# A change to a kernel

A Trainium2 kernel in raw Bass. Each change is traced through the code before it is run; then its result is given, and at the end why.

## The inputs

From the reference program:

~~~python
D_MODEL = 1024
BATCH = 1
SEQ = 1024
DEPTH = 1
CHUNK = 64
HEAD_DIM = 64
PLE_DIM = 256
EPS = 1e-6
A_HEADS = 8
A_KV_HEADS = 2
A_GROUP = A_HEADS // A_KV_HEADS
A_WINDOW = 128
A_BAND_CHUNKS = A_WINDOW // CHUNK
A_WIDTH = A_HEADS * HEAD_DIM
A_QKV = (A_HEADS + 2 * A_KV_HEADS) * HEAD_DIM
B_HEADS = 16
B_HEAD_DIM = 64
B_WIDTH = B_HEADS * B_HEAD_DIM
B_GROUPS = 2
B_STATE = 128
B_CONV = 4
B_XBC = B_WIDTH + 2 * B_GROUPS * B_STATE
B_IN = B_WIDTH + B_XBC + B_HEADS
C_HEADS = 8
C_WIDTH = C_HEADS * HEAD_DIM
C_LEFT_CHUNKS = 8
C_BAND_CHUNKS = C_LEFT_CHUNKS + 1
C_REL_FUTURE = CHUNK - 1
C_REL_PAST = 256
C_REL_SIZE = C_REL_FUTURE + C_REL_PAST + 1
C_QKV = 3 * C_WIDTH
MIX_WIDTH = A_WIDTH + B_WIDTH + C_WIDTH
IN_WIDTH = A_QKV + B_IN + C_QKV
PEER_HEADS = 8
PEER_KEYS = 128
PEER_EXPERTS = PEER_KEYS * PEER_KEYS
PEER_KEY_DIM = 256
PEER_TOPK = 16
PEER_TOKEN_BLOCK = 128
kernel_name = "hybrid_stream_swa_ssd_chunkrel_peer"
~~~

The reference program's inputs, by name, type and shape:

~~~text
x: float32 [1, 1024, 1024]
p: float32 [1, 1, 1024, 256]
mix_norm: float32 [1, 1024]
w_in: float32 [1, 1024, 4880]
a_q_norm: float32 [1, 64]
a_k_norm: float32 [1, 64]
a_sinks: float32 [1, 8]
a_out_norm: float32 [1, 512]
b_conv_w: float32 [1, 4, 1536]
b_conv_b: float32 [1, 1536]
b_dt_bias: float32 [1, 16]
b_a_log: float32 [1, 16]
b_d: float32 [1, 16]
b_out_norm: float32 [1, 1024]
c_q_norm: float32 [1, 64]
c_k_norm: float32 [1, 64]
c_rel_bias: float32 [1, 8, 320]
c_out_norm: float32 [1, 512]
w_out: float32 [1, 2048, 1024]
ffn_norm: float32 [1, 1024]
peer_w_query: float32 [1, 1024, 2048]
peer_sub_keys: float32 [1, 8, 2, 128, 128]
peer_u: float32 [1, 16384, 1024]
peer_v: float32 [1, 16384, 1024]
ple_norm: float32 [1, 1024]
ple_w_gate: float32 [1, 1024, 1024]
ple_w_proj: float32 [1, 256, 1024]
~~~

## The kernel

This version passes the check below. Parts that the changes do not touch are left out, as marked.

~~~python
from contextlib import ExitStack
import numpy as np
import concourse.bass as bass
from concourse import mybir
F32 = mybir.dt.float32
U32 = mybir.dt.uint32
ALU = mybir.AluOpType
ACT = mybir.ActivationFunctionType
AX = mybir.AxisListType
P = 128
SEQ, D = 1024, 1024
TILES = SEQ // P
# ... lines 13 to 16 left out
A_HEADS, A_KV = 8, 2
A_WIDTH, A_QKV = 512, 768
A_PAIRS = A_HEADS // 2
# ... lines 20 to 30 left out
PH, PK, PKD, TOPK = 8, 128, 256, 16
KK = PH * TOPK
GT = 2
GROUPS = TILES // GT
NG = GT * P
RW, UNIT, WCH = 3, 512, 4
RU, RV, Q = 7, 9, 4
STEPS = P // Q
MORE_U, MORE_V = 4, 4
KEPT = 2
GROW_U, GROW_V = 735, 693
# ... lines 42 to 44 left out
SEG_PARTS = 4
# ... lines 46 to 48 left out
LAST = TILES - 1
QUERY_UNITS = 4
LATER = dict(PE=0, ACT=0, DVE=0, SP=0)
PROJECTED = ("aq", "ck", "cq", "cv")
U_AKV, U_P, U_X, U_Z, U_O, U_Q, UNITS = 0, 1, 9, 15, 19, 27, 35
KEPT_BLOCKS = (U_O + 4, U_O + 5, U_O + 6, U_O + 7, U_Q + 1)
CONSTS = dict(mix_gain=DCH, out_gain=16, ple_gain=DCH, qk_gain=4, sink=A_HEADS, rows=3 * B_HEADS, taps=XCH * B_CONV, conv_bias=XCH,
# ... lines 56 to 63 left out
def blend(*lists):
    at = [((i + 0.5) / len(steps), n, i) for n, steps in enumerate(lists) for i in range(len(steps))]
    return [lists[n][i] for _, n, i in sorted(at)]
def half_of(half):
    return slice(half * 512, (half + 1) * 512)
def tiles_of(g):
    return range(g * GT, g * GT + GT)
def c_items(g, half):
    return [(half * 4 + i, t) for i in range(4) for t in tiles_of(g)]
def c_keys(t):
    return range(max(0, t - C_BAND + 1), t + 1)
def c_units(g, half):
    units = [[]]
    for n, (_, t) in enumerate(c_items(g, half)):
        for k in c_keys(t):
            if len(units[-1]) == 4 or (units[-1] and n - units[-1][0][0] > 1):
                units.append([])
            units[-1].append((n, k))
    return units
def a_steps(g):
    pairs = [(t, p) for t in tiles_of(g) for p in range(A_PAIRS)]
    out = [("a_s", *pairs[0]), ("a_s", *pairs[1]), ("a_t", *pairs[0])]
# ... lines 86 to 91 stand in the diff
        if i + 1 < len(pairs):
            out.append(("a_t", *pairs[i + 1]))
    return out
def project(g, unit):
    return [("p", g, unit, half) for half in range(2)]
def projected_steps(g):
# ... lines 98 to 106 stand in the diff
        items, units = c_items(g, half), c_units(g, half)
        out += [("c_s", g, half, 0), ("c_s", g, half, 1)]
        ahead = 2
        for u, parts in enumerate(units):
            out.append(("c_u", g, half, u))
            for n, k in parts:
                if k == items[n][1] and ahead < len(items):
                    out.append(("c_s", g, half, ahead))
                    ahead += 1
            if u:
                out.append(("c_v", g, half, u - 1))
# ... lines 118 to 128 stand in the diff
def scan_steps(t):
    halves = lambda kind: [(kind, t, c) for c in range(B_GROUPS)]
    sums = [("b_seg", t)] if t < GT else [("b_seg", t, i) for i in range(SEG_PARTS)]
    return sums + halves("b_turn") + [("b_cb", t)] + halves("b_off") + halves("b_diag") + halves("b_state")
def o_order(g):
    if g:
        return [(c, part) for c in range(2) for part in range(4)]
    return [(c, first + i) for first in (0, 2) for c in range(2) for i in range(2)]
# ... lines 137 to 142 left out
def query_steps(g, units):
    out = []
    for u in units:
        if g and u == 0:
            first, second = ([("p1", t, u, half) for half in range(2)] for t in tiles_of(g))
            out += turned_norm(g * GT) + first[:1] + turned_norm(g * GT + 1) + second[:1] + [("hold", g * GT)] + first[1:] + second[1:]
        else:
            out += project(g, f"q{u}")
# ... lines 151 to 158 stand in the diff
    first, second = (scan_steps(t) for t in tiles_of(g))
    gates = [("z_gate", t) for t in tiles_of(g)]
    turned = [[("y_t", "b", t, half) for half in range(2)] for t in tiles_of(g)]
    mixed = [("y_t", which, t, 0) for which in "ac" for t in tiles_of(g)]
    if g == 0:
        beside = blend([[step] for step in c[2:]], [silu + z[1:2], first[:1] + z[2:3]])
        out += bias + c[:2] + z[:1] + [step for steps in beside for step in steps] + [("y_n", g)] + z[3:] + mixed
        out += first[1:4] + second[:1] + first[4:6] + o[:1] + first[6:] + [("z_silu", g)] + gates[:1]
        out += second[1:4] + [("b_n", 0, 1)] + second[4:6] + o[1:2] + second[6:] + gates[1:] + [("b_n", 1, 1)]
        out += turned[0] + own_o(0) + [("n2", 0, 1)]
    else:
        out += silu + bias + c + [("y_n", g)] + z + first[:SEG_PARTS] + mixed + first[SEG_PARTS:] + second + [("z_silu", g)] + gates + [("b_n", g * GT, GT)]
        out += o[:2] + turned[0] + turned[1] + o[2:]
        for t in tiles_of(g):
# ... lines 173 to 184 left out
    out += own_o(1, (1, 1), (0, 2)) + second[:1] + own_o(1, (0, 3)) + second[1:]
    return out + second_keys[:1] + own_o(1, (1, 2)) + second_keys[1:] + [("g_exp", 1)]
def second_tile():
    first, first_keys = query_of(1, 0)
    second, second_keys = query_of(1, 1)
    return [own_o(1, (1, 3)), [("n2", 1, 1)] + turned_norm(1) + first, first_keys[:1] + second[:1] + first_keys[1:],
            second[1:], second_keys]
def through_hbm(t):
# ... lines 193 to 199 stand in the diff
    t, h, s = n // KK, n // TOPK % PH, n % TOPK
    out = [("slot", n)]
    k = n // TOPK + 2
    if 2 <= k < TILES * PH and 2 <= s <= 12 and s % 2 == 0:
# ... lines 204 to 210 stand in the diff
    if t < LAST and h == 6 and s == 8 and through_hbm(t + 1):
        out.append(("un_in", t + 1))
    if n < SEQ and n % PART == PART - 1:
        out.append(("gelu", n // PART))
    if t < LAST and h == PH - 1 and s == TOPK - 1:
        out.append(("un", t + 1))
    if PART < n <= SEQ + 1 and n % PART == 1:
        out.append(("weigh", n // PART - 1))
    done = n - P - BEHIND
    if done % P == 0 and done >= 0:
        out.append(("add", done // P))
    row = n + 3 - BEHIND
    if 0 <= row < SEQ and row % (EDGE * Q) == 0:
        out.append(("spread", row // (EDGE * Q)))
# ... lines 225 to 239 left out
def beside_slots():
    todo = {}
    def put(n, step):
        todo.setdefault(n, []).append(step)
# ... lines 244 to 249 left out
    for g, (begin, end) in zip(range(1, GROUPS), FRONT_SPANS):
        steps = front_steps(g) + query_steps(g, range(QUERY_UNITS))
        cost = np.cumsum([PACE.get(st[0], 0.2) for st in steps])
        n, first, last = begin, slot_time(begin), slot_time(end)
# ... lines 254 to 258 left out
    for m in range(TILES * PARTS):
# ... lines 260 to 267 left out
def whole_program(later):
    out, todo = before_slots(), beside_slots()
    for n in range(SLOTS):
        out += slot_steps(n) + todo.get(n - later, [])
# ... lines 272 to 279 left out
class Bank:
    def __init__(self, place, before, waits, begin, done):
        self.place, self.n, self.waits, self.begin, self.done = place, before, waits, begin, done
class BankPlan:
    def __init__(self):
        self.filled, self.copied, self.banks, self.used = {}, {}, {}, {}
        self.last, self.held, self.turn = {}, {}, 0
    def take(self, key, pool, width, copies, counted=True, hold=False):
        free = [b for b in pool if b not in self.held.values()]
        places = [(b,) for b in free] if width == 1 else [(b, b + 1) for b in free if b % 2 == 0 and b + 1 in free]
        place = min(places, key=lambda banks: (max(self.used.get(b, -1) for b in banks), banks))
        name = "b" + "".join(str(b) for b in place)
        waits = sorted({self.last[b] for b in place if b in self.last})
        begin = self.copied.get(name, 0)
        self.banks[key] = Bank(name, self.filled.get(name, 0), waits, begin, begin + copies)
        self.filled[name] = self.filled.get(name, 0) + counted
        self.copied[name] = begin + copies
        self.turn += 1
        for b in place:
            self.last[b] = (name, begin + copies)
            self.used[b] = self.turn
            if hold:
                self.held[key, b] = b
    def release(self, key):
        for held in [h for h in self.held if h[0] == key]:
            self.turn += 1
            self.used[self.held.pop(held)] = self.turn
def plan_banks():
    plan = BankPlan()
    copies_of = dict(akv=3, aq=2, ck=2, cq=2, cv=1)
    singles = dict(n1_t=1, a_k=GT, a_turn=1, c_turn=1, a_t=1, c_u=1, x=3, z=1, dt=1, b_turn=2, b_cb=2, b_off=1, b_diag=1,
# ... lines 311 to 316 left out
    for n, step in order:
        kind, *at = step
        vacated = vacated or step == ("n1", 1) or kind == "p1"
# ... lines 320 to 326 left out
        elif kind == "p":
            g, unit, half = at
            for lt in range(GT):
                if half == 0 or unit == "akv":
                    plan.take(("p", g, unit, lt), pool, 1, copies_of.get(unit, 1), hold=True)
# ... lines 332 to 334 left out
        elif kind == "zh":
            g, u, half = at
            for t in tiles_of(g):
                if half == 0:
                    plan.take(("z", t, u), pool, 1, 1, hold=True)
            for t in tiles_of(g):
# ... lines 341 to 356 left out
        elif kind in ("a_s", "c_s"):
            plan.take(step, pool, 2, 2 if kind == "a_s" else 1)
        elif kind == "b_seg" and at[0] >= GT:
            plan.take(step, pool, 1, 1)
        elif kind == "cs":
            plan.take(step, pool, 1, 4 if at[0] else 5)
        elif kind == "a_v" and at[1] == 0:
            plan.take(("a_out", at[0]), pool, 1, 1, counted=False, hold=True)
        elif kind == "a_o":
            plan.release(("a_out", at[0]))
        elif kind == "c_v" and at[2] == 0:
# ... lines 368 to 370 left out
        elif kind in ("g_mm", "g_ple") and at[1] == 0:
            plan.take((kind, at[0]), pool, 2, 1, hold=(kind == "g_ple" and at[0] == LAST))
        elif kind in singles:
            t = at[1] if kind == "y_t" else at[0]
            plan.take(step, pool, 1, 4 if kind in ("n1_t", "y_t", "g_t") and by_scalar(kind, t) else singles[kind])
# ... lines 376 to 386 left out
class Trunk:
    def __init__(self, nc, ctx, io):
# ... lines 389 to 392 left out
        self.bank = plan.banks
        program = whole_program(0)
        self.sq_no = {at: n for n, at in enumerate((g, unit, lt) for g in range(GROUPS) for unit in ("akv", "aq", "ck", "cq") for lt in range(GT))}
        self.pv_no = ordinals(program, "a_v", "c_v")
        self.root_no = ordinals(program, "root")
        self.half_no = {st: n for n, st in enumerate(st for st in program if (st[0] == "p" and st[3] == 0) or (st[0] in ("p1", "o1") and frees_block(*st)) or (st[0] == "o" and st[3] < 3) or (st[0] == "zh" and st[3] == 0))}
        self.ps = ctx.enter_context(nc.psum_tensor("ps", [P, 8, 512], F32))
# ... lines 400 to 427 left out
        self.cs = sb("cs", [P, HB])
# ... lines 429 to 495 left out
        self.rs = sb("rs", [P, TILES])
        self.spread = sb("spread", [P, 32 + 2 * EDGE * Q * 32])
        self.wT = sb("wT", [P, PART])
        self.scores = sb("scores", [P, 2, PH, 2 * PK])
# ... lines 500 to 521 left out
        self.after = dram("after", (SEQ, D))
# ... lines 523 to 535 left out
        for g in range(GROUPS):
            t = g * GT + GT - 1
            ends = ([("p", g, "akv", 1)] + [("p", g, unit, half) for unit in PROJECTED for half in range(2)]
# ... lines 539 to 541 left out
            for i, step in enumerate(ends):
                if g * UNITS + i in self.turn_of:
                    self.block_end.setdefault(step, []).append(self.turn_of[g * UNITS + i])
        sem = lambda name: ctx.enter_context(nc.semaphore(name))
        used = sorted({b.place for b in self.bank.values()})
        self.filled = {p: sem(f"filled_{p}") for p in used}
# ... lines 548 to 556 left out
        (self.consts_in, self.row_in, self.tile_here, self.tile_held, self.h_out, self.scores_taken, self.consts_made, self.a_dist, self.ext_made,
# ... lines 558 to 561 left out
         self.raw_full, self.conv_full, self.silu_full, self.dt_soft, self.dt_exp, self.dt_done, self.dtA_full, self.tables_full,
# ... lines 563 to 566 left out
         self.stored) = (sem(name) for name in (
# ... lines 568 to 572 left out
            "raw_full conv_full silu_full dt_soft dt_exp dt_done dtA_full tables_full "
# ... lines 574 to 578 left out
    def const_parts(self):
        at, parts = 0, []
        for n in CONSTS.values():
            parts.append(self.consts[:, at:at + n])
            at += n
        return parts
    def u_slot(self, n):
        if n < GROW_U:
            return self.u_ring[:, n % RU, :], self.u_in[n % RU], n // RU * 16 + 16
        turn, slot = divmod(n - GROW_U, RU + MORE_U)
        if slot < MORE_U:
            return self.u_more[slot], self.u_in[RU + slot], turn * 16 + 16
        return self.u_ring[:, slot - MORE_U, :], self.u_in[slot - MORE_U], (GROW_U // RU + turn) * 16 + 16
# ... lines 592 to 610 left out
    def v_slot(self, n):
        if n < GROW_V:
            return self.v_ring[:, n % RV, :], self.v_in[n % RV], n // RV * 16 + 16
        turn, slot = divmod(n - GROW_V, RV + MORE_V)
        if slot < MORE_V:
            return self.v_more[:, slot, :], self.v_in[RV + slot], turn * 16 + 16
        return self.v_ring[:, slot - MORE_V, :], self.v_in[slot - MORE_V], (GROW_V // RV + turn) * 16 + 16
def sync_program(nc, sp, k, io):
# ... lines 619 to 622 left out
    def filled(key):
        b = k.bank[key]
        sp.wait_ge(k.filled[b.place], b.n + 1)
# ... lines 626 to 628 left out
    def load_block(turn):
        u = k.in_ring[turn]
        if turn >= RW:
            end = next(step for step, turns in k.block_end.items() if turn - RW in turns)
# ... lines 633 to 644 left out
        sp.dma_start(k.block(u), k.block_src(u)).then_inc(k.w_in[turn % RW], 16)
# ... lines 646 to 651 left out
    def begin():
# ... lines 653 to 673 left out
    def before_out(g):
        if g:
            copied(("y_t", "b", g * GT + GT - 1, 1))
        else:
            filled(("c_s", 0, 1, 4 * GT - 1))
        for lt in range(GT):
# ... lines 680 to 683 left out
    def keep_tiles(g):
        for t in filter(through_hbm, tiles_of(g)):
            sp.wait_ge(k.un_full, t + 1)
            sp.dma_start(rows(k.stream, t), k.h_of(t)).then_inc(k.h_out, 16)
        if g + 1 < GROUPS:
            for lt in range(GT):
                filled(("o", g, 1, lt))
            for t in tiles_of(g + 1):
# ... lines 692 to 704 left out
        for lt in range(GT):
# ... lines 706 to 722 left out
        for half in range(2):
            sp.wait_ge(k.g_done, t + 1 + half)
            sp.dma_start(rows(k.out, t)[:, half_of(half)], k.hg[:, t % 2, half_of(half)]).then_inc(k.stored, 16)
    begin()
    for step in whole_program(LATER["SP"]):
        kind, *at = step
        if step == ("p", 0, "aq", 1):
            keep_bias_rows()
        elif step == ("p", 0, "ck", 1):
# ... lines 732 to 734 left out
        elif kind == "c_bias":
            g, i = at
            copied(("a_s", g * GT + GT - 1, A_PAIRS - 1))
            sp.wait_ge(k.skew_cut, 16 * 2 * C_HEADS)
            load_c_bias(g, i)
        elif kind == "c_s":
# ... lines 741 to 745 left out
        elif step == ("cs", 0):
# ... lines 747 to 779 left out
        for turn in k.block_end.get(step, ()):
            if turn + RW < len(k.in_ring):
                load_block(turn + RW)
    sp.wait_ge(k.stored, 16 * (TILES + 1))
# ... lines 784 to 804 left out
        for lt in range(GT):
# ... lines 806 to 817 left out
        row, here, _ = k.u_slot(n)
# ... lines 819 to 830 left out
        row, here, _ = k.v_slot(n)
# ... lines 832 to 839 left out
def scalar_program(nc, act, k):
    chain = Chain(act, k.act_link)
    act_fn = nc.scalar.activation
    def filled(key):
        b = k.bank[key]
        act.wait_ge(k.filled[b.place], b.n + 1)
        return b, k.place[b.place], k.copied[b.place]
# ... lines 847 to 849 left out
    def root(mean, width):
        return act_fn(mean, mean, ACT.Sqrt, bias=k.eps[:, 0:1], scale=1.0 / width)
    def n1(g):
        if g >= 2:
            act.wait_ge(k.tile_held, g - 1)
            act.wait_ge(k.h_out, 16 * (g - 1))
        if g == 0:
            chain.link(act_fn(k.ms[:, 0:1], k.eps[:], ACT.Sqrt, bias=k.eps[:, 0:1], scale=1.0))
        for lt in range(GT):
            act.wait_ge(k.x_here[lt], 16 * (g + 1))
# ... lines 860 to 865 stand in the diff
    def a_bias(g):
        if g == 0:
            act.wait_ge(k.a_dist, 2)
        else:
            b = k.bank["q_s", g * GT - 1, QUERY_UNITS - 1]
            act.wait_ge(k.filled[b.place], b.n + 1)
        act.wait_ge(k.xn_full, GT * (g + 1))
        for i in range(A_HEADS):
# ... lines 874 to 880 left out
    def project(g, unit, half):
        if half == 0:
            return
        for lt, t in enumerate(tiles_of(g)):
            _, ps, copied_ = filled(("p", g, unit, lt))
            if unit == "akv":
# ... lines 887 to 889 left out
            elif unit == "aq":
# ... lines 891 to 895 left out
            elif unit in ("ck", "cq"):
# ... lines 897 to 904 left out
    def head_roots(g, kind):
        last = k.sq_no[g, "aq" if kind == "a" else kind, GT - 1]
        act.wait_ge(k.sq_sum, last + 1)
        at, n = dict(a=(0, 20), ck=(20, 16), cq=(36, 16))[kind]
        root(k.hm[:, at:at + n], HD).then_inc(k.rooted, 1)
    def gains():
        act.wait_ge(k.qk_ready, 2)
    def a_k(g):
        if g == 0:
            gains()
        _, ps, copied_ = filled(("a_k", g))
        for lt, t in enumerate(tiles_of(g)):
            act_fn(k.kT_a[:, t % 3, :], ps[:, lt * P:(lt + 1) * P], ACT.Copy, scale=k.qk_gain[:, 1:2]).then_inc(copied_, 1)
    def a_turn(t):
        _, ps, copied_ = filled(("a_turn", t))
        lt = t % GT
        act_fn(k.qT_a[:, :, lt * P:(lt + 1) * P], ps.rearrange("p (a n) -> p a n", n=P), ACT.Copy, scale=k.qk_gain[:, 0:1]).then_inc(copied_, 1)
    def c_turn(t, kind):
        _, ps, copied_ = filled(("c_turn", t, kind))
        lt = t % GT
        dst, gain = ((k.kT_c[:, :, t % 6, :], k.qk_gain[:, 3:4]) if kind == "ck" else
                     (k.qT_c[:, :, lt * P:(lt + 1) * P], k.qk_gain[:, 2:3]))
        act_fn(dst, ps.rearrange("p (a n) -> p a n", n=P), ACT.Copy, scale=gain).then_inc(copied_, 1)
    def a_s(t, p):
        o, lt = t * A_PAIRS + p, t % GT
        n = min(t + 1, 2) * P
        copied(("a_s", t, p))
        for side in range(2):
            i = p + 4 * side
            part = k.a_logits[:, o % 2, side, 0:n]
            act_fn(part, part, ACT.Exp, bias=k.a_neg[:, lt, i:i + 1], scale=-1.0, accum_out=k.a_sum[:, lt, i:i + 1]).then_inc(k.a_p_full, 1)
# ... lines 936 to 942 stand in the diff
    def c_s(g, half, n):
        i, t = c_items(g, half)[n]
        o, lt = (g * 2 + half) * 8 + n, t % GT
        copied(("c_s", g, half, n))
        part = k.c_logits[:, o % 2, 0:len(c_keys(t)) * P]
        act_fn(part, part, ACT.Exp, bias=k.c_neg[:, lt, i:i + 1], scale=-1.0, accum_out=k.c_sum[:, lt, i:i + 1]).then_inc(k.c_p_full, 1)
    def x_copy(g, c):
        _, ps, copied_ = filled(("x", g, c))
# ... lines 951 to 966 left out
    def dt_soft(g):
# ... lines 968 to 970 left out
        act.wait_ge(k.dt_soft, g + 1)
        chain.link(act_fn(k.soft[:, 1, :], k.soft[:, 1, :], ACT.Exp, scale=-1.0))
        act_fn(k.soft[:, 1, :], k.soft[:, 1, :], ACT.Ln, bias=1.0).then_inc(k.dt_exp, 1)
    def cs(g):
        b, ps, copied_ = filled(("cs", g))
        n = GT * B_HEADS
        act_fn(k.cs[:], ps[:, 0:n], ACT.Copy).then_inc(copied_, 1)
# ... lines 978 to 984 left out
        _, ps, copied_ = filled(("z", t, u))
        act_fn(k.z_of(t // GT)[:, t % GT, u * UNIT:(u + 1) * UNIT], ps, ACT.Copy).then_inc(copied_, 1)
    def y_n(g):
# ... lines 988 to 994 left out
        root(k.ms[:, 2:6], 512).then_inc(k.yn_root, 1)
# ... lines 996 to 998 left out
    def b_seg_part(t, i):
        g, lt = divmod(t, GT)
        b, ps, copied_ = filled(("b_seg", t, i))
        if i == 0 and lt == 0:
            act.wait_ge(k.pv_done, k.pv_no["c_v", g, 1, len(c_units(g, 1)) - 1] + 1)
# ... lines 1004 to 1006 left out
        for j in range(heads):
            hd = i * heads + j
            at = lt * B_HEADS + hd
            last = act_fn(k.seg[:, hd, :], ps[:, j * P:(j + 1) * P], ACT.Relu, bias=k.cs[:, at:at + 1], scale=-1.0)
# ... lines 1011 to 1014 left out
    def b_seg(t):
        act.wait_ge(k.seg1_in if t else k.seg0_in, 16)
        lt, seg = t % GT, k.seg_of(t)
        for hd in range(B_HEADS):
            at = lt * B_HEADS + hd
            last = act_fn(seg[:, hd, :], seg[:, hd, :], ACT.Relu, bias=k.cs[:, at:at + 1], scale=-1.0)
# ... lines 1021 to 1025 left out
            cols = slice(j * HD, (j + 1) * HD)
            last = act_fn(dst[:, cols], ps[:, cols], ACT.Copy, scale=table[:, at + j:at + j + 1])
        return last
    def b_turn(t, c):
        b, ps, copied_ = filled(("b_turn", t, c))
        copied(("y_t", "b", t - GT, 1))
        act.wait_ge(copied_, b.begin + 1)
        scale_heads(k.y_b[:, t % GT, c * B_HALF:(c + 1) * B_HALF], ps, k.rows[:, 2, :], c * 8).then_inc(copied_, 1)
    def b_off(t, c):
# ... lines 1035 to 1041 stand in the diff
            for u in range(2):
                copied(("z", t, u))
        act_fn(k.z_of(g), k.z_of(g), ACT.Silu).then_inc(k.z_full, 1)
    def b_n(t, n):
        act.wait_ge(k.gated, t + n)
        if t >= GT:
            act.wait_ge(k.bn_full, t)
        at = 6 + t % GT
# ... lines 1050 to 1052 left out
        root(k.ms[:, at:at + n], B_WIDTH).then_inc(k.bn_root, 1)
# ... lines 1054 to 1057 left out
    def n2(t, n):
        g = t // GT
        for lt in range(t % GT, t % GT + n):
# ... lines 1061 to 1063 left out
        root(k.rs[:, t:t + n], D).then_inc(k.n2_root, 1)
# ... lines 1065 to 1069 left out
        _, ps, copied_ = filled(("n2_t", t, half))
        lt = t % GT
        act_fn(k.uT[:, 4 * half:4 * half + 4, lt * P:(lt + 1) * P], ps.rearrange("p (c n) -> p c n", n=P), ACT.Copy).then_inc(copied_, 1)
    def q_t(t, u):
        _, ps, copied_ = filled(("q_t", t, u))
        act_fn(k.qT[:, t % GT, :], ps, ACT.Copy).then_inc(copied_, 1)
    def q_s(t, u):
        _, ps, copied_ = filled(("q_s", t, u))
        if t >= 2:
            act.wait_ge(k.scores_taken, (t - 2) * PH + 2 * u + 2)
# ... lines 1080 to 1090 left out
        _, ps, copied_ = filled(("w_turn", m))
        act_fn(k.wT[:], ps[:, 0:PART], ACT.Copy).then_inc(copied_, 1)
    def rows_of_values(m):
        _, ps, copied_ = filled(("rows", m))
# ... lines 1095 to 1099 left out
        _, ps, copied_ = filled(key)
        for c in range(4):
            act_fn(dst[:, c, :], ps[:, c * P:(c + 1) * P], ACT.Copy, scale=gains[:, c:c + 1]).then_inc(copied_, 1)
    def n1_t(t, half):
        four = slice(4 * half, 4 * half + 4)
        copy_scaled(("n1_t", t, half), k.uT[:, four, t % GT * P:(t % GT + 1) * P], k.mix_gain[:, four])
    def y_t(which, t, half):
        at = dict(a=0, b=4 + 4 * half, c=12)[which]
# ... lines 1108 to 1122 left out
    def g_root(t):
# ... lines 1124 to 1127 left out
        else:
            act.wait_ge(k.sum_full, TILES + 1)
# ... lines 1130 to 1132 left out
        root(k.g_ms[:, 0:1], D).then_inc(k.g_root, 1)
    def g_p(t):
        _, ps, copied_ = filled(("g_p", t))
        act_fn(k.p_T, ps[:, 0:PLE].rearrange("p (c n) -> p c n", n=P), ACT.Copy).then_inc(copied_, 1)
    def g_sig(t):
        b, ps, copied_ = filled(("g_mm", t))
# ... lines 1139 to 1141 left out
        if t < LAST:
            act_fn(k.gate, ps, ACT.Sigmoid, scale=k.g_ms[:, 0:1]).then_inc(copied_, 1)
            return
        for half in range(2):
            act.wait_ge(k.filled[b.place], b.n + 1 + half)
            act_fn(k.gate[:, half_of(half)], ps[:, half_of(half)], ACT.Sigmoid, scale=k.g_ms[:, 0:1]).then_inc(copied_, 1)
    act.wait_ge(k.consts_made, 6)
    for step in whole_program(LATER["ACT"]):
# ... lines 1150 to 1155 stand in the diff
        elif kind == "p":
            project(*at)
        elif kind == "root":
            head_roots(*at)
        elif kind == "a_k":
            a_k(*at)
        elif kind == "a_turn":
            a_turn(*at)
        elif kind == "c_turn":
            c_turn(*at)
        elif kind == "a_s":
# ... lines 1167 to 1174 stand in the diff
            copy_turned(step, k.pv_no["c_v", at[0], at[1], at[2]], len(c_units(at[0], at[1])[at[2]]))
        elif kind == "x":
            x_copy(*at)
        elif kind == "x_silu":
            x_silu(*at)
        elif kind == "dt_soft":
            dt_soft(*at)
        elif kind == "cs":
            cs(*at)
        elif kind == "z":
            z(*at)
        elif kind == "zh":
            g, u, half = at
            if half:
                for t in tiles_of(g):
# ... lines 1190 to 1198 left out
        elif kind == "b_cb":
            b_cb(*at)
# ... lines 1201 to 1218 left out
        elif kind == "n1_t" and by_scalar("n1_t", at[0]):
            n1_t(*at)
# ... lines 1221 to 1236 left out
def vector_program(nc, dve, k):
# ... lines 1238 to 1243 left out
    def filled(key):
        b = k.bank[key]
        dve.wait_ge(k.filled[b.place], b.n + 1)
        return b, k.place[b.place], k.copied[b.place]
# ... lines 1248 to 1275 left out
    def n1_t(t, half):
        if t == 0 and half == 0:
            dve.wait_ge(k.consts_in, 16)
        _, ps, copied_ = filled(("n1_t", t, half))
        lt = t % GT
        tt(k.uT[:, 4 * half:4 * half + 4, lt * P:(lt + 1) * P], ps.rearrange("p (c n) -> p c n", n=P),
           k.mix_gain[:, 4 * half:4 * half + 4].unsqueeze(2).broadcast_to([P, 4, P]), ALU.mult).then_inc(copied_, 1)
    def square_sums(g, unit):
        for lt in range(GT):
            b = k.bank["p", g, unit, lt]
            at, n = dict(akv=(lt * 10 + 8, 2), aq=(lt * 10, 8), ck=(20 + lt * 8, 8), cq=(36 + lt * 8, 8))[unit]
            dve.wait_ge(k.copied[b.place], b.begin + 1)
            o = k.sq_no[g, unit, lt]
            nc.vector.tensor_reduce(k.hm[:, at:at + n], heads(k.sq[:, o % 2, 0:n * HD]), axis=AX.X, op=ALU.add).then_inc(k.sq_sum, 1)
    def head_roots(g, kind):
        dve.wait_ge(k.rooted, k.root_no["root", g, kind] + 1)
        at, n = dict(a=(0, 20), ck=(20, 16), cq=(36, 16))[kind]
        chain.link(nc.vector.reciprocal(k.hm[:, at:at + n], k.hm[:, at:at + n]))
        for lt in range(GT):
            if kind == "a":
                for unit in ("akv", "aq"):
# ... lines 1297 to 1306 left out
    def a_s(t, p):
        _, ps, copied_ = filled(("a_s", t, p))
        o, (g, lt) = t * A_PAIRS + p, divmod(t, GT)
        if o == 0:
            dve.wait_ge(k.ext_out, 32)
            dve.wait_ge(k.sink_turned, 1)
        if lt == 0 and p == 0:
            dve.wait_ge(k.a_bias_full, A_HEADS * (g + 1))
        n = min(t + 1, 2) * P
        for side in range(2):
            i = p + 4 * side
# ... lines 1318 to 1328 stand in the diff
        chain.link(tt(total, total, k.a_sink[:, lt, :], ALU.add))
        chain.link(nc.vector.reciprocal(total, total))
        dve.wait_ge(k.pv_done, k.pv_no["a_v", t, A_PAIRS - 1] + 1)
        b = k.bank["a_out", t]
        tt(heads(k.y_a[:, lt, :]), heads(k.place[b.place]), spread_heads(total, A_HEADS), ALU.mult).then_inc(k.copied[b.place], 1)
    def far_bias(g, i):
        copied(("a_s", g * GT + GT - 1, A_PAIRS - 1))
        far = k.c_bias[:, i, 0:C_FAR]
        chain.link(nc.vector.memset(far, 0.0))
        nc.vector.memset(far[CHUNK:P, 0:CHUNK], -NEG).then_inc(k.far_made, 1)
    def c_s(g, half, no):
        _, ps, copied_ = filled(("c_s", g, half, no))
# ... lines 1341 to 1343 left out
        o, lt, n = (g * 2 + half) * 8 + no, t % GT, len(c_keys(t)) * P
# ... lines 1345 to 1348 left out
    def c_o(g, half):
# ... lines 1350 to 1352 left out
        dve.wait_ge(k.pv_done, k.pv_no["c_v", g, half, len(c_units(g, half)) - 1] + 1)
        b = k.bank["c_out", g, half]
        for lt in range(GT):
# ... lines 1356 to 1365 left out
                chain.link(ins)
        ins.then_inc(k.conv_full, 1)
    def dt(g):
        _, ps, copied_ = filled(("dt", g))
        if g == 0:
            dve.wait_ge(k.consts_in, 16)
        tt(by_tile(k.soft[:, 0, :]), by_tile(ps[:, 0:GT * B_HEADS]), row_of(0), ALU.add).then_inc(copied_, 1)
    def dt_soft(g):
# ... lines 1374 to 1379 stand in the diff
        if g == 0:
            dve.wait_ge(k.rows_ready, 1)
        if g >= 2:
            filled(("b_seg", g * GT - 1, SEG_PARTS - 1))
        stt(by_tile(k.dtA[:]), by_tile(k.dt[:]), -1.0, row_of(1), ALU.mult, ALU.mult).then_inc(k.dtA_full, 1)
    def cs(g):
        b, ps, copied_ = filled(("cs", g))
        n = GT * B_HEADS
        dve.wait_ge(copied_, b.begin + (3 if g else 4))
        tt(k.to_end[:], ps[:, 2 * P:2 * P + n], k.cs[:], ALU.subtract).then_inc(copied_, 1)
    def of_heads(table, t, c):
        at = t % GT * B_HEADS + c * 8
        return spread_heads(table[:, at:at + 8], 8)
    def b_turn(t, c):
        _, ps, copied_ = filled(("b_turn", t, c))
        cols = slice(c * B_HALF, (c + 1) * B_HALF)
        tt(heads(k.xdt[:, cols]), heads(ps), of_heads(k.dt, t, c), ALU.mult).then_inc(copied_, 1)
# ... lines 1397 to 1404 stand in the diff
        b, ps, copied_ = filled(("b_off", t, c))
        if c == 0:
            dve.wait_ge(k.tables_full, g + 1)
        cols = slice(c * B_HALF, (c + 1) * B_HALF)
        if t < GT:
            tt(heads(k.xend[:, cols]), heads(ps), of_heads(k.from_start, t, c), ALU.mult).then_inc(copied_, 1)
        tt(heads(k.state[:, cols]), heads(k.state[:, cols]), of_heads(k.whole, t, c), ALU.mult).then_inc(k.state_full, 1)
        if c == 0:
            dve.wait_ge(k.seg_exp, t + 1)
            copied(("b_cb", t))
# ... lines 1415 to 1423 left out
        _, ps, copied_ = filled(("b_diag", t, c))
# ... lines 1425 to 1427 left out
        _, ps, copied_ = filled(("b_state", t, c))
# ... lines 1429 to 1437 left out
    def y_t(which, t, half):
        _, ps, copied_ = filled(("y_t", which, t, half))
        lt = t % GT
        at = dict(a=0, b=4 + 4 * half, c=12)[which]
# ... lines 1442 to 1444 left out
        _, ps, copied_ = filled(("o", g, c, lt))
# ... lines 1446 to 1461 left out
        for lt in range(t % GT, t % GT + n):
# ... lines 1463 to 1469 left out
    def top(kk, step):
        if step < 2:
            t, head = divmod(kk, PH)
# ... lines 1473 to 1501 left out
        else:
            par, at = kk // PH % 2, kk % PH * TOPK
            if kk >= 2 * PH:
                b = k.bank["rows", (kk - 2 * PH) // 2]
                dve.wait_ge(k.filled[b.place], b.n + 1)
                _, here, count = k.u_slot((kk - 2 * PH + 1) * TOPK - 1)
# ... lines 1508 to 1511 left out
    def g_norm(kk):
        dve.wait_ge(k.gexp_full, kk + 1)
        chain.link(nc.vector.reciprocal(k.gsum[:], k.gsum[:]))
        at = kk % PH * TOPK
        ts(k.gates[:, kk // PH % 2, at:at + TOPK], k.gexp[:], k.gsum[:, 0:1], None, ALU.mult).then_inc(k.gates_full, 1)
# ... lines 1517 to 1556 left out
        for half in range(2):
# ... lines 1558 to 1560 left out
        _, ps, copied_ = filled(("g_t", t, half))
        tt(k.fT[:, half * 4:half * 4 + 4, :], ps.rearrange("p (c n) -> p c n", n=P),
           k.ple_gain[:, half * 4:half * 4 + 4].unsqueeze(2).broadcast_to([P, 4, P]), ALU.mult).then_inc(copied_, 1)
    def g_out(t):
        b, ps, copied_ = filled(("g_ple", t))
        if t == LAST:
            mixed = k.bank["g_mm", t]
            for half in range(2):
                cols = half_of(half)
                dve.wait_ge(k.copied[mixed.place], mixed.begin + 1 + half)
                tt(k.gate[:, cols], ps[:, cols], k.gate[:, cols], ALU.mult).then_inc(copied_, 1)
                dve.wait_ge(copied_, b.begin + 1 + half)
                tt(k.hg[:, t % 2, cols], k.hg[:, t % 2, cols], k.gate[:, cols], ALU.add).then_inc(k.g_done, 1)
            return
        copied(("g_mm", t))
        tt(k.gate, ps, k.gate, ALU.mult).then_inc(copied_, 1)
        dve.wait_ge(copied_, b.done)
# ... lines 1578 to 1584 stand in the diff
                make_a_bias()
        elif kind == "n1_t" and not by_scalar("n1_t", at[0]):
            n1_t(*at)
        elif kind == "p_sum":
            square_sums(*at)
            if step == ("p_sum", 0, "akv"):
# ... lines 1591 to 1600 stand in the diff
            far_bias(*at)
        elif kind == "c_s":
            c_s(*at)
        elif kind == "c_o":
# ... lines 1605 to 1614 stand in the diff
            inverse(k.yn_root, at[0] + 1, k.ms[:, 2:6], k.yn_rs)
        elif kind == "b_turn":
            b_turn(*at)
        elif kind == "b_cb":
            b_cb(*at)
        elif kind == "b_off":
            b_off(*at)
        elif kind == "b_diag":
# ... lines 1623 to 1656 left out
def tensor_program(nc, pe, k):
    mm, turn = nc.tensor.matmul, nc.tensor.transpose
# ... lines 1659 to 1681 left out
    def n1_t(t, half):
        pe.wait_ge(k.xn_full, t + 1)
        ps, filled = open_(("n1_t", t, half))
        for c in range(4):
            at = (4 * half + c) * P
            last = turn(ps[:, c * P:(c + 1) * P], k.xn[:, t % GT, at:at + P], ident)
        last.then_inc(filled, 1)
    def project(g, unit, half):
        if unit == "akv":
            for t in tiles_of(g):
                for part in range(2):
                    copied(("n1_t", t, part))
            w = block(g, U_AKV)
            for lt, t in enumerate(tiles_of(g)):
# ... lines 1696 to 1704 left out
        for lt, t in enumerate(tiles_of(g)):
# ... lines 1706 to 1726 left out
    def a_k(g):
        pe.wait_ge(k.hn_full, hn_count(g, "a"))
        ps, filled = open_(("a_k", g))
        for lt in range(GT):
            last = turn(ps[:, lt * P:(lt + 1) * P], k.kn_a[:, lt, :], ident)
        last.then_inc(filled, 1)
    def hn_count(g, kind):
        return g * 4 * GT + dict(a=2 * GT, ck=3 * GT, cq=4 * GT)[kind]
    def a_turn(t):
        ps, filled = open_(("a_turn", t))
        for a in range(A_PAIRS):
            last = turn(ps[:, a * P:(a + 1) * P], k.qn_a[:, t % GT, a].rearrange("p s d -> p (s d)"), ident)
        last.then_inc(filled, 1)
    def c_turn(t, kind):
        pe.wait_ge(k.hn_full, hn_count(t // GT, kind))
        ps, filled = open_(("c_turn", t, kind))
        cn = k.cn[:, "kq".index(kind[1]), t % GT, :]
        for a in range(4):
            last = turn(ps[:, a * P:(a + 1) * P], cn[:, a * P:(a + 1) * P], ident)
# ... lines 1746 to 1748 left out
    def a_s(t, p):
        copied(("a_turn", t))
        copied(("a_k", t // GT))
        ps, filled = open_(("a_s", t, p))
# ... lines 1753 to 1758 left out
    def a_t(t, p):
        o = t * A_PAIRS + p
        pe.wait_ge(k.a_p_full, 2 * (o + 1))
        ps, filled = open_(("a_t", t, p))
        n = len(a_keys(t))
        for side in range(2):
            for j in range(n):
                at = (side * n + j) * P
                last = turn(ps[:, at:at + P], k.a_logits[:, o % 2, side, j * P:(j + 1) * P], ident)
        last.then_inc(filled, 1)
    def a_v(t, p):
        copied(("a_t", t, p))
        ps, _ = open_(("a_out", t)) if p == 0 else again(("a_out", t))
        no, n = k.pv_no["a_v", t, p], len(a_keys(t))
# ... lines 1773 to 1778 left out
    def y_t(which, t, half):
# ... lines 1780 to 1786 left out
        ps, filled = open_(("y_t", which, t, half))
        for c in range(4):
            last = turn(ps[:, c * P:(c + 1) * P], src[:, c * P:(c + 1) * P], ident)
        last.then_inc(filled, 1)
    def c_s(g, half, no):
        i, t = c_items(g, half)[no]
        copied(("c_turn", t, "cq"))
        copied(("c_turn", t, "ck"))
        ps, filled = open_(("c_s", g, half, no))
# ... lines 1796 to 1799 left out
    def c_u(g, half, u):
# ... lines 1801 to 1803 left out
        ps, filled = open_(("c_u", g, half, u))
        for j, (n, kt) in enumerate(parts):
            at = (kt - c_keys(items[n][1])[0]) * P
            last = turn(ps[:, j * P:(j + 1) * P], k.c_logits[:, (first + n) % 2, at:at + P], ident)
        last.then_inc(filled, 1)
    def c_v(g, half, u):
        parts, items = c_units(g, half)[u], c_items(g, half)
        copied(("c_u", g, half, u))
# ... lines 1812 to 1814 left out
        ps, _ = again(("c_out", g, half)) if u else open_(("c_out", g, half))
        no = k.pv_no["c_v", g, half, u]
# ... lines 1817 to 1824 left out
        ps, filled = open_(("x", g, c))
# ... lines 1826 to 1831 left out
        ps, filled = open_(("dt", g))
        for lt in range(GT):
# ... lines 1834 to 1837 left out
    def cs(g):
        pe.wait_ge(k.dtA_full, g + 1)
        ps, filled = open_(("cs", g))
# ... lines 1841 to 1846 left out
        ps, filled = open_(("b_seg", t, i))
# ... lines 1848 to 1852 left out
    def b_turn(t, c):
        pe.wait_ge(k.silu_full, t // GT + 1)
        ps, filled = open_(("b_turn", t, c))
        for j in range(4):
            last = turn(ps[:, j * P:(j + 1) * P], k.xbc[:, 4 * c + j, cols(t)], ident)
        last.then_inc(filled, 1)
    def b_cb(t):
        ps, filled = open_(("b_cb", t))
        for c in range(B_GROUPS):
            turn(ps[:, c * P:(c + 1) * P], k.xbc[:, 8 + c, cols(t)], ident)
# ... lines 1863 to 1872 left out
        ps, filled = open_(("b_off", t, c))
# ... lines 1874 to 1876 left out
        ps, filled = open_(("b_diag", t, c))
# ... lines 1878 to 1881 left out
    def b_state(t, c):
        pe.wait_ge(k.xend_full, t * B_GROUPS + c + 1)
        copied(("b_cb", t))
        ps, filled = open_(("b_state", t, c))
# ... lines 1886 to 1888 left out
        ps, filled = open_(("z", t, u))
# ... lines 1890 to 1892 left out
    def z_half(g, u, half):
        w = block(g, U_Z + 2 * u + half)
        for t in tiles_of(g):
# ... lines 1896 to 1902 left out
    def o(g, c, part):
        w = block(g, U_O + o_order(g).index((c, part)))
        if c == 0:
            for t in tiles_of(g):
                copied(("y_t", *(("a", t, 0), ("c", t, 0), ("b", t, 0), ("b", t, 1))[part]))
        for lt, t in enumerate(tiles_of(g)):
# ... lines 1909 to 1919 left out
        ps, filled = again(("o", t // GT, c, t % GT)) if part else open_(("o", t // GT, c, t % GT))
# ... lines 1921 to 1926 left out
    def n2_t(t, half):
        pe.wait_ge(k.un_full, t + 1)
        ps, filled = open_(("n2_t", t, half))
        for c in range(4):
            at = (4 * half + c) * P
            last = turn(ps[:, c * P:(c + 1) * P], k.un[:, t % GT, at:at + P], ident)
        last.then_inc(filled, 1)
    def q_t(t, u):
        copied(("p", t // GT, f"q{u}", t % GT))
        ps, filled = open_(("q_t", t, u))
        for j in range(4):
            last = turn(ps[:, j * P:(j + 1) * P], k.q[:, t % GT, j * P:(j + 1) * P], ident)
# ... lines 1939 to 1942 left out
        ps, filled = open_(("q_s", t, u))
# ... lines 1944 to 1953 left out
        ps, filled = open_(("rows", m))
# ... lines 1955 to 1957 left out
        ps, filled = open_(("w_turn", m))
# ... lines 1959 to 1971 left out
        for half in range(2):
# ... lines 1973 to 1978 left out
    def g_p(t):
        pe.wait_ge(k.p_in, t * 16 + 16)
        ps, filled = open_(("g_p", t))
        for c in range(PLE // P):
            last = turn(ps[:, c * P:(c + 1) * P], k.p_tok[:, c * P:(c + 1) * P], ident)
        last.then_inc(filled, 1)
    def g_t(t, half):
# ... lines 1986 to 1989 left out
        else:
            pe.wait_ge(k.sum_full, TILES + half)
        ps, filled = open_(("g_t", t, half))
        for c in range(4):
            at = (half * 4 + c) * P
            last = turn(ps[:, c * P:(c + 1) * P], k.sum_of(t)[:, at:at + P], ident)
# ... lines 1996 to 2001 left out
        ps, filled = again(("g_mm", t))
# ... lines 2003 to 2013 left out
        ps, filled = again(("g_ple", t))
# ... lines 2015 to 2020 left out
    for step in whole_program(LATER["PE"]):
        kind, *at = step
        if kind == "n1_t":
            n1_t(*at)
# ... lines 2025 to 2028 left out
        elif kind == "a_k":
            a_k(*at)
        elif kind == "a_turn":
            a_turn(*at)
        elif kind == "c_turn":
            c_turn(*at)
        elif kind == "a_s":
            a_s(*at)
        elif kind == "a_t":
            a_t(*at)
        elif kind == "a_v":
            a_v(*at)
        elif kind == "y_t":
            y_t(*at)
        elif kind == "c_s":
            c_s(*at)
        elif kind == "c_u":
            c_u(*at)
        elif kind == "c_v":
            c_v(*at)
# ... lines 2049 to 2052 left out
        elif kind == "cs":
            cs(*at)
# ... lines 2055 to 2058 left out
        elif kind == "b_cb":
            b_cb(*at)
# ... lines 2061 to 2123 left out
    for at in [0, c0 + C_WIDTH, c0, c0 + 2 * C_WIDTH]:
# ... lines 2125 to 2133 left out
def constants(of, dt_weights):
# ... lines 2135 to 2139 left out
    parts += [twice(of(name)) for name in ("a_q_norm", "a_k_norm", "c_q_norm", "c_k_norm")] + [repeated(of("a_sinks"))]
    parts += [repeated(of(name)) for name in ("b_dt_bias", "b_a_log", "b_d")] + [taps, by_channel(of("b_conv_b")), dt_weights]
    return np.ascontiguousarray(np.concatenate(parts, axis=1))
def kernel(**inputs):
# ... lines 2144 to 2150 left out
    arrays["keys_turned"] = np.ascontiguousarray(of("peer_sub_keys").reshape(2 * PH, PK, P).transpose(2, 0, 1).reshape(P, -1))
# ... lines 2152 to 2156 left out
~~~

## The check

Each version is built for the chip and then run in the instruction-level simulator with its race detector on. The run must end, and the outputs must be finite and agree with the reference within bounds. A version can fail by a data race, a semaphore race, a deadlock, NaN or inf, wrong values, a read of memory that it has not written, or a refusal by the build. The simulator fills memory that was never written with NaN and refuses most reads of bytes that still belong to an earlier tile.

## Change 1, to the kernel above

~~~diff
--- before.py
+++ after.py
@@ -86,6 +86,8 @@
     for i, (t, p) in enumerate(pairs):
         if i + 2 < len(pairs):
             out.append(("a_s", *pairs[i + 2]))
+        if p == A_PAIRS - 1:
+            out.append(("a_e", t))
         out.append(("a_v", t, p))
         if p == A_PAIRS - 1:
             out.append(("a_o", t))
@@ -98,9 +100,14 @@
     turn = lambda kind: [("c_turn", t, kind) for t in tiles_of(g)]
     (aq0, aq1), (ck0, ck1), (cq0, cq1), (cv0, cv1) = (project(g, unit) for unit in PROJECTED)
     sums = lambda unit: ("p_sum", g, unit)
-    return ([("p", g, "akv", 1), aq0, sums("akv"), aq1, ck0, sums("aq"), ("root", g, "a"), ck1] + [("a_k", g)]
-            + [("a_turn", t) for t in tiles_of(g)] + [sums("ck"), ("root", g, "ck"), cq0, cq1] + turn("ck")
-            + [cv0, sums("cq"), ("root", g, "cq"), cv1] + turn("cq"))
+    norm = lambda kind: ("hnorm", g, kind)
+    if g:
+        return ([("p", g, "akv", 1), aq0, sums("akv"), aq1, ck0, sums("aq"), ("root", g, "a"), ck1, norm("a"), sums("ck"), ("root", g, "ck"), cq0]
+                + [("a_k", g)] + [("a_turn", t) for t in tiles_of(g)] + [norm("ck"), cq1] + turn("ck")
+                + [cv0, sums("cq"), ("root", g, "cq"), cv1, norm("cq")])
+    return ([("p", g, "akv", 1), aq0, sums("akv"), aq1, ck0, sums("aq"), ("root", g, "a"), norm("a"), ck1] + [("a_k", g)]
+            + [("a_turn", t) for t in tiles_of(g)] + [sums("ck"), ("root", g, "ck"), norm("ck"), cq0, cq1] + turn("ck")
+            + [cv0, sums("cq"), ("root", g, "cq"), norm("cq"), cv1] + turn("cq"))
 def c_steps(g):
     out = []
     for half in range(2):
@@ -118,11 +125,11 @@
         out += [("c_v", g, half, len(units) - 1), ("c_o", g, half)]
     return out
 def x_steps(g):
-    out = [("dt", g), ("dt_soft", g)]
+    between = {0: [("dt_soft", g)], 1: [("dt_end", g)], 3: [("cs", g)]} if g else {1: [("cs", g)]}
+    out = [("dt", g)] if g else [("dt", g), ("dt_soft", g), ("dt_end", g)]
     for c in range(XCH):
         out.append(("x", g, c))
-        if c == 1:
-            out.append(("cs", g))
+        out += between.get(c, [])
         if c:
             out.append(("x_conv", g, c - 1))
     return out + [("x_conv", g, XCH - 1)]
@@ -151,8 +158,11 @@
         out += [(st, t, u) for st in ("q_t", "q_s") for t in tiles_of(g)]
     return out
 def front_steps(g):
-    out = [("n1", g)] + [("n1_t", t, half) for t in tiles_of(g) for half in range(2)]
-    out += projected_steps(g) + blend(a_steps(g), x_steps(g))
+    out = [("n1", g), ("n1_r", g)] + [("n1_t", t, half) for t in tiles_of(g) for half in range(2)]
+    a = a_steps(g)
+    if g:
+        a = a[:3] + [("c_turn", t, "cq") for t in tiles_of(g)] + a[3:]
+    out += projected_steps(g) + blend(a, x_steps(g))
     silu, bias = [("x_silu", g)], [("c_bias", g, 0), ("c_bias", g, 1)]
     c, o = c_steps(g), o_steps(g)
     z = [("zh", g, u, half) for u in range(2) for half in range(2)] if g else [("z", t, u) for u in range(2) for t in tiles_of(g)]
@@ -193,7 +203,7 @@
     return t >= GT and t % GT > 0
 def norm_no(t):
     return t if t < GT else GT - 1 + t // GT
-PACE = dict(n1=9.0, n1_t=1.2, p=4.7, a_k=0.7, a_turn=1.2, c_turn=1.2, a_s=0.9, a_t=1.2, a_v=0.9, c_s=1.2, c_u=1.2, c_v=0.9, x=3.7,
+PACE = dict(n1=5.0, n1_r=4.5, n1_t=1.2, p=4.7, a_k=0.7, a_turn=1.2, c_turn=1.2, a_s=0.9, a_t=1.2, a_v=0.9, c_s=1.2, c_u=1.2, c_v=0.9, x=3.7,
             dt=1.8, cs=0.4, z=4.7, zh=4.7, y_n=9.0, b_seg=1.4, b_turn=1.2, b_cb=1.0, b_off=4.0, b_diag=3.5, b_state=0.6, y_t=1.2, b_n=12.0, o=4.7, n2=4.0, o1=1.8, p1=1.8,
             n2_t=1.2, q_t=1.2, q_s=1.2)
 def slot_steps(n):
@@ -204,7 +214,7 @@
         out.append(("top", k, s // 2 - 1))
     if 2 <= k - 1 < TILES * PH and s == 1:
         out.append(("g_exp", k - 1))
-    if 2 <= k - 1 < TILES * PH and s == 3:
+    if 2 <= k - 1 < TILES * PH and s == 6:
         out.append(("g_norm", k - 1))
     if n == 1:
         out.append(("g_norm", 1))
@@ -860,6 +870,7 @@
             mean = k.ms[:, lt:lt + 1]
             chain.link(act_fn(k.xn[:, lt, :], k.x_in[:, lt, :], ACT.Square, accum_out=mean))
             root(mean, D).then_inc(k.n1_root, 1)
+    def n1_scale(g):
         for lt in range(GT):
             act.wait_ge(k.n1_rs, GT * g + lt + 1)
             act_fn(k.xn[:, lt, :], k.x_in[:, lt, :], ACT.Copy, scale=k.ms[:, lt:lt + 1]).then_inc(k.xn_full, 1)
@@ -936,7 +947,7 @@
     def copy_turned(key, no, n):
         _, ps, copied_ = filled(key)
         act_fn((k.pT_a if key[0] == "a_t" else k.pT_c)[:, no % 2, 0:n, :], ps[:, 0:n * P].rearrange("p (k n) -> p k n", n=P), ACT.Copy).then_inc(copied_, 1)
-    def a_o(t):
+    def a_sinks(t):
         act.wait_ge(k.se_full, t + 1)
         part = k.a_sink[:, t % GT, :]
         act_fn(part, part, ACT.Exp, scale=-1.0).then_inc(k.se_exp, 1)
@@ -1035,7 +1046,8 @@
         _, ps, copied_ = filled(("b_off", t, c))
         scale_heads(k.xend[:, c * B_HALF:(c + 1) * B_HALF], ps, k.from_start, t % GT * B_HEADS + c * 8).then_inc(copied_, 1)
     def b_cb(t):
-        _, ps, copied_ = filled(("b_cb", t))
+        b, ps, copied_ = filled(("b_cb", t))
+        act.wait_ge(copied_, b.begin + 1)
         act_fn(k.bnat, ps[:, 0:2 * P], ACT.Copy).then_inc(copied_, 1)
     def z_silu(g):
         for t in tiles_of(g):
@@ -1150,6 +1162,8 @@
         kind, *at = step
         if kind == "n1":
             n1(*at)
+        elif kind == "n1_r":
+            n1_scale(*at)
             a_bias(*at)
         elif kind == "p1":
             first_query(*at)
@@ -1167,8 +1181,8 @@
             a_s(*at)
         elif kind == "a_t":
             copy_turned(step, k.pv_no["a_v", at[0], at[1]], 2 * min(at[0] + 1, 2))
-        elif kind == "a_o":
-            a_o(*at)
+        elif kind == "a_e":
+            a_sinks(*at)
         elif kind == "c_s":
             c_s(*at)
         elif kind == "c_u":
@@ -1318,11 +1332,13 @@
             nc.vector.tensor_tensor_reduce(
                 out=k.a_logits[:, o % 2, side, 0:n], in0=ps[:, side * 512:side * 512 + n], in1=k.a_bias[:, i, 2 * P - n:],
                 scale=1.0, scalar=k.sink[:, i:i + 1], op0=ALU.add, op1=ALU.min, accum_out=k.a_neg[:, lt, i:i + 1]).then_inc(copied_, 1)
-    def a_o(t):
+    def a_sinks(t):
         lt = t % GT
         for p in range(A_PAIRS):
             copied(("a_s", t, p))
         tt(k.a_sink[:, lt, :], k.sink[:], k.a_neg[:, lt, :], ALU.subtract).then_inc(k.se_full, 1)
+    def a_o(t):
+        lt = t % GT
         dve.wait_ge(k.se_exp, t + 1)
         dve.wait_ge(k.a_p_full, (t + 1) * A_HEADS)
         total = k.a_sum[:, lt, :]
@@ -1374,6 +1390,7 @@
         copied(("dt", g))
         chain.link(ts(k.soft[:, 2, :], k.soft[:, 0, :], 0.0, None, ALU.max))
         stt(k.soft[:, 1, :], k.soft[:, 2, :], 2.0, k.soft[:, 0, :], ALU.mult, ALU.subtract).then_inc(k.dt_soft, 1)
+    def dt_end(g):
         dve.wait_ge(k.dt_exp, g + 1)
         tt(k.dt[:], k.soft[:, 1, :], k.soft[:, 2, :], ALU.add).then_inc(k.dt_done, 1)
         dve.wait_ge(k.dt_done, g + 1)
@@ -1397,8 +1414,7 @@
         if t < GT:
             tt(heads(k.y_b[:, t % GT, cols]), heads(ps), spread_heads(k.rows[:, 2, c * 8:c * 8 + 8], 8), ALU.mult).then_inc(copied_, 1)
     def b_cb(t):
-        b, ps, copied_ = filled(("b_cb", t))
-        dve.wait_ge(copied_, b.begin + 1)
+        _, ps, copied_ = filled(("b_cb", t))
         tt(heads(k.cbm, P), heads(ps[:, 2 * P:4 * P], P), k.tri[:].unsqueeze(1).broadcast_to([P, B_GROUPS, P]), ALU.mult).then_inc(copied_, 1)
     def b_off(t, c):
         g, o = t // GT, t * B_GROUPS + c
@@ -1578,7 +1594,7 @@
         tt(k.sum_of(t), k.sum_of(t), k.gate, ALU.add).then_inc(k.g_done, 1)
     for step in whole_program(LATER["DVE"]):
         kind, *at = step
-        if kind == "n1":
+        if kind == "n1_r":
             for lt, t in enumerate(tiles_of(at[0])):
                 inverse(k.n1_root, t + 1, k.ms[:, lt:lt + 1], k.n1_rs)
             if at[0] == 0:
@@ -1591,10 +1607,12 @@
                 make_c_bias()
             elif step == ("p_sum", 0, "aq"):
                 scale_gains()
-        elif kind == "root":
+        elif kind == "hnorm":
             head_roots(*at)
         elif kind == "a_s":
             a_s(*at)
+        elif kind == "a_e":
+            a_sinks(*at)
         elif kind == "a_o":
             a_o(*at)
         elif kind == "c_bias":
@@ -1605,10 +1623,11 @@
             c_o(*at)
         elif kind == "x_conv":
             x_conv(*at)
-        elif kind == "dt":
+        elif kind == "dt_soft":
             dt(*at)
-        elif kind == "dt_soft":
             dt_soft(*at)
+        elif kind == "dt_end":
+            dt_end(*at)
         elif kind == "cs":
             cs(*at)
         elif kind == "y_n":
~~~

### Trace

1. Hunks, in diff order.
- `a_steps`: new step `a_e` before a tile's last `a_v`.
- `projected_steps`: new `hnorm` steps. For g>0, `a_k`, `a_turn` and `root ck` move, and the cq turns leave the list.
- `x_steps`: `dt_end` is new; for g>0, `dt_soft` follows x0, `dt_end` x1 and `cs` x3.
- `front_steps`: `n1_r` is new, and cq turns go after `a[:3]` for g>0.
- `PACE`: costs only.
- `slot_steps`: `g_norm` goes from s=3 to s=6.
- ACT: `n1_scale` split off, `a_sinks` on `a_e`, and `b_cb` waits `begin + 1`.
- DVE: `a_sinks` split from `a_o`, `dt_end` split off, the `b_cb` wait removed; dispatch on `n1_r`, `hnorm`, `a_e`, `dt_soft`, `dt_end`.

2. Common rule. Every engine walks one global list with `LATER` all 0. A cycle needs a step whose wait is met only by a later step of that list, with each engine blocked in front of it, or two engines' parts of one step that wait for each other. Each moved piece is tested against this.

3. `a_e`. The first tile gives a_s(0,0), a_s(0,1), a_t(0,0), and so on. At i=3 the list has a_s(1,1), a_e(0), a_v(0,3), a_o(0). DVE `a_sinks` waits for `copied(("a_s", t, p))` of all four pairs, all emitted earlier, and increments `se_full` to t+1. ACT waits `se_full >= t+1`, exponentiates in place and increments `se_exp`. DVE `a_o` waits `se_exp >= t+1` before reading `a_sink`. Does a_s(t+1) overwrite the `a_neg` being subtracted? It writes lane `lt` of the other tile. The last tile, 7, runs the same way with count 8. `a_sink[:, lt, :]` was last read by a_o(t-2), earlier on DVE and passed through `chain.link`. Closed.

4. `n1` / `n1_r`. ACT `n1` leaves roots in `ms[:, lt]` and increments `n1_root`. DVE at `n1_r` waits t+1, inverts and increments `n1_rs`. ACT `n1_scale` waits `GT * g + lt + 1`: 1 and 2 for g=0, 7 and 8 for g=3. `a_bias` follows on ACT, so its wait `xn_full >= GT * (g + 1)` is met by its own earlier instructions. DVE's g=0 `make_a_bias` moves with it and supplies `a_dist`. For g>0 slot work may fall between the two steps; the other `ms` columns printed are 2:6 and 6 onward, while the allocations around `xn` are left out.

5. `hnorm`. DVE order is unchanged: sums akv, sums aq, norm a, sums ck, norm ck, sums cq, norm cq. ACT `root` waits `sq_sum >= last + 1`, given by sums just before it. `root_no` still keys on `root` steps, and DVE waits `rooted >= root_no[...] + 1`. `hm` ranges 0:20, 20:36 and 36:52 are disjoint, so an early ck root harms nothing. `hn_full` still rises a, ck, cq, matching `hn_count`. Does PE reach `a_k` before norm a? It waits `hn_full`, and norm a is earlier in the list.

6. Banks under `hnorm` for g>0. Copies of ck finish on Activation at `("p", g, "ck", 1)`, ahead of both `a_turn` steps. Could an `a_turn` take a ck bank? `take` picks the least recently used of the banks not held; the copies of akv and aq are complete after norm a. Even on a ck bank, no front step of DVE stands before norm ck, and ACT has already done root ck. Pool lines are left out; no failure shown.

7. Cq turns. They come after norm cq and before `c_steps`; `c_s` keeps both `copied(("c_turn", ...))` waits. The writes to `qT_c` come later than before, still ahead of the readers.

8. `dt`. For g>0, a has 30 steps and x 28, so between `dt` and `dt_soft` stand a_s(pair 1), x0 and one a_t. The dt bank is now freed by DVE at `dt_soft`. Could one of those steps need that bank? They take 2+1+1 banks, and least-recently-used choice avoids dt's bank unless the pool is very small. DVE then computes `soft[:, 0]`, waits `copied(("dt", g))`, and fills `soft` 2 and 1. ACT turns `soft[:, 1]` and increments `dt_exp`; `dt_end` waits g+1. `cs` waits `dtA_full >= g+1`, given by `dt_end` earlier (after x1 against x3, or before x0 for g=0). Conv order is unchanged.

9. `b_cb`. The Trainium skill's PSUM page states that ACT and DVE reads of one bank and quadrant collide, so an order is needed. Formerly ACT then DVE; now DVE reads `ps[:, 2 * P:4 * P]` and increments to begin+1, and ACT waits `copied_ >= b.begin + 1` before reading `ps[:, 0:2 * P]`. Only DVE can supply that first increment. Was the removed DVE wait guarding something else? `cbm` is written by DVE, and `copied(("b_cb", t))` at c==0 still waits for both. `bnat` is covered by `filled`: PE b_state(t-1) precedes PE b_cb(t), and the TensorE page says matmuls complete in order.

10. `g_norm` at s=6. In slot n=16 (k=3), kk=2 gets `g_exp` at n=17 and `g_norm` at n=22, formerly n=19. Its consumer `weigh` works on heads below n//16, each normalised earlier. A last trip, kk=63, has `g_norm` at n=998, before slot 1008 uses that head. DVE's wait on `gexp_full` also kept later `top` steps from overwriting what ACT's exp reads. Now `top(k, 1)` at s=4 and `top(k, 2)` at s=6 come before it. Step 1 is a side search (`if step < 2`). Step 2 would race only if it writes the final top values. Those lines are left out. Steps 3 to 5 still follow `g_norm`, and so does whatever releases the next `g_exp`, if it follows step 3.

11. Weighing. Printed waits close every moved access. The riskiest are `top(k, 2)` ahead of the `gexp_full` wait, then bank reuse before late norms. Neither is shown to fail. The riskiest printed new access, ACT's `b_cb` read, is closed by `act.wait_ge(copied_, b.begin + 1)`. The forecast is a pass, with a data race as the main alternative.

Verdict before the run: it passes the check (chance of passing: 71 in 100).

### Result

The version passed the check.

## Why change 1 passed

A near version failed with a data race:

~~~text
PsumBankConflict: PSUM bank conflict (core 0): Activation READ(ps) and the earlier DVE READ(ps) both use PSUM bank 6, partitions 0-31, and nothing orders them: the earlier instruction is DVE instruction #171 and engine Activation is only synchronized with DVE instructions through #162.
Prior Instruction I-12307 : DVE TensorTensor wait:S[filled_b6]>=5 out=[dt.float32@front_set+25856:[[26118, 128], [1, 256]]] in=[dt.float32@ps_set+3328:[[4096, 128], [1, 256]], dt.float32@tri_set:[[128, 128], [0, 2], [1, 128]]] op=AluOpType.mult  update:S[copied_b6]++1
[cut]
~~~

From that version to this one:

~~~diff
--- before.py
+++ after.py
@@ -1047,5 +1047,6 @@
         scale_heads(k.xend[:, c * B_HALF:(c + 1) * B_HALF], ps, k.from_start, t % GT * B_HEADS + c * 8).then_inc(copied_, 1)
     def b_cb(t):
-        _, ps, copied_ = filled(("b_cb", t))
+        b, ps, copied_ = filled(("b_cb", t))
+        act.wait_ge(copied_, b.begin + 1)
         act_fn(k.bnat, ps[:, 0:2 * P], ACT.Copy).then_inc(copied_, 1)
     def z_silu(g):
~~~

The order of the two `b_cb` reads was the easiest thing to break. One PSUM tile holds both operands: DVE reads `ps[:, 2 * P:4 * P]` and Activation reads `ps[:, 0:2 * P]`. The change removes DVE's `dve.wait_ge(copied_, b.begin + 1)`, which had put DVE second. Both engines then wait only on the same `filled` count. The new `act.wait_ge(copied_, b.begin + 1)` puts Activation second, because only DVE can supply that first increment. Since the waits face one way only, they form no cycle.

The near version lacks just this Activation wait. Its message names a DVE TensorTensor with `tri` as input, reading `ps` at element 3328 = 6 * 512 + 256. That is the second half of bank 6, and it updates `copied_b6`. Activation was synchronized only through DVE #162, while this read is #171. The Activation instruction's own line is cut, so it is likely the `k.bnat` copy.

The deciding rule is on the Trainium skill's PSUM page, and the message agrees: two engines may not access one bank and quadrant at once, even when both read and the columns are disjoint. Later readers stay covered by `copied(("b_cb", t))`, printed in DVE's `b_off` and PE's `b_state`.

The order on a chip is not run.

The trace in hindsight. The forecast was right. Step 9 decided it: it found the reversed order and the wait that makes it. Step 11 is false in "Printed waits close every moved access": step 10 itself says of `top(k, 2)` "Those lines are left out", and step 6 says "Pool lines are left out". Recounted and correct: 30 and 28 blended steps, n=22 and n=998 for `g_norm`, and `n1_rs` 7 and 8. Step 6 (bank choice), step 8 (pool size), step 10 (`top` and `weigh`) and part of step 9 (who reads `bnat`) rested on left-out lines or a guess. The pass settles in the simulator the doubts about `top` ahead of `g_norm`, bank reuse before the late norms and the later dt read.

To carry over. When a change swaps which of two engines first reads a shared PSUM bank, check that removing one engine's wait comes with a wait on the other, even if both only read and their columns are disjoint.
